# A change to a kernel

A Trainium2 kernel in raw Bass. Each change is traced through the code before it is run; then its result is given, and at the end why.

## The inputs

From the reference program:

~~~python
D_MODEL = 1024
BATCH = 1
SEQ = 256
DEPTH = 2
HEAD_DIM = 64
D_MIX = D_MODEL
RWKV_HEADS = (3 * D_MIX) // (8 * HEAD_DIM)
D_RWKV = RWKV_HEADS * HEAD_DIM
ATTN_HEADS = (3 * D_MIX) // (8 * HEAD_DIM)
D_ATTN = ATTN_HEADS * HEAD_DIM
D_CONV = D_MIX - D_RWKV - D_ATTN
DECAY_LORA = 32
ICLR_LORA = 32
GATE_LORA = 64
CONV_WIDTH = 31
DILATED_PATTERNS = ((128, 1), (512, 4), (2048, 16))
ATTN_BLOCK = 128
D_FF = 2816
NORM_EPS = 1e-6
RWKV_GN_EPS = 64e-5
CONV_LN_EPS = 1e-5
D_SHIFT = 3 * D_RWKV + DECAY_LORA + ICLR_LORA + GATE_LORA
D_IN = D_SHIFT + 3 * D_ATTN + 2 * D_CONV
DEPTH_2 = 1
GRID_W = 64
CTX_LEN = 256
ROPE_BASE = 10000.0
EPS = 1e-6
BLK = 128
A_HEADS = 8
A_KV_HEADS = 2
WINDOW = 128
SSM_HEADS = 16
SSM_HEADDIM = 64
SSM_INNER = SSM_HEADS * SSM_HEADDIM
SSM_GROUPS = 2
SSM_STATE = 128
SSM_CONV = 3
SSM_CHUNK = 128
SSM_BC = SSM_GROUPS * SSM_STATE
SSM_XBC = SSM_INNER + 2 * SSM_BC
C_HEADS = 8
C_KV_HEADS = 2
FFN_CONV = 3
A_Q_W = A_HEADS * HEAD_DIM
def setup_inputs(seed=0):
    out = dict(first_inputs(seed))
    for name, value in second_inputs(seed + 1).items():
        if name != "x":
            out[name + "_2"] = value
    return out
def setup_inputs(seed=0):
    import zlib
    import numpy as np
    out = dict(_drawn_inputs(seed))
    spreads = {}
    factors = {'rwkv_w2': 4.467,
     'rwkv_k_k': 3.731,
     'rwkv_ln_w': 2.791,
     'rwkv_ln_b': 6.896,
     'attn_q_norm': 5.808,
     'attn_k_norm': 5.654,
     'conv_dw_b': 3.348,
     'conv_ln_b': 7.238,
     'ctx_2': 5.66,
     'b_mod_2': 3.82,
     'norm1_2': 7.196,
     'norm2_2': 5.331,
     'a_sink_2': 8.0,
     'ssm_conv_b_2': 29.576,
     'ssm_D_2': 64.0,
     'ssm_norm_2': 8.0,
     'c_q_norm_2': 8.0,
     'c_k_norm_2': 8.0,
     'ffn_conv_b_2': 8.0}
    for name, (base, spread) in spreads.items():
        noise = np.random.default_rng([zlib.crc32(name.encode()), seed]).standard_normal(out[name].shape)
        drawn = base * np.exp(spread * noise) if base else spread * noise
        out[name] = jnp.asarray(drawn.astype(out[name].dtype))
    for name, factor in factors.items():
        out[name] = (out[name] * factor).astype(out[name].dtype)
    return out
~~~

## The kernel

This version passes the check below. Parts that the changes do not touch are left out, as marked.

~~~python
import math
from collections import namedtuple
from contextlib import ExitStack
import numpy as np
import concourse.bass as bass
import concourse.mybir as mybir
from concourse.alu_op_type import AluOpType as ALU
F32 = mybir.dt.float32
BF16 = mybir.dt.bfloat16
F32R = mybir.dt.float32r
ACT = mybir.ActivationFunctionType
AX = mybir.AxisListType
P = 128
T = 256
DM = 1024
KT = DM // P
FF = 2816
FT = FF // P
DEPTH = 2
HD = 64
NH = 6
# ... lines 22 to 24 left out
NPROB = 2 * NH
# ... lines 26 to 28 left out
LAYER_UNITS = 3 * FT // 2 + 12 + 4 + 4 + 3 * FT // 2
LAST_UNITS = 24 + 28 + 8 + 4 + 3 * FT // 2
NEG = -1.0e30
ARENA = 212832
# ... lines 33 to 41 left out
SP2, SP2_N = _columns([("c", 16), ("b_mod", 48), ("norm1", KT), ("norm2", KT), ("final", KT), ("conv_w", 36),
# ... lines 43 to 46 left out
CL, CL_N = _columns([("cum", 2 * P), ("strict", P), ("incl", P), ("level", 6 * P), ("first", P),
                     ("bias", NH * (P + T))])
CS, CS_N = _columns([("window", 2 * T), ("cos", T), ("sin", T), ("rot", P), ("fwd", 2 * T), ("bwd", 2 * T)])
# ... lines 50 to 55 left out
def constants():
# ... lines 57 to 83 left out
    cs = np.zeros((P, CS_N), np.float32)
# ... lines 85 to 91 left out
    rot = np.zeros((P, P))
# ... lines 93 to 128 left out
for _h in range(NH):
# ... lines 130 to 133 left out
def spread(*streams):
    out = []
    n = max(len(x) for x in streams)
    at = [0] * len(streams)
    for i in range(1, n + 1):
        for k, x in enumerate(streams):
            while at[k] < len(x) and at[k] * n < len(x) * i:
                out.append(x[at[k]])
                at[k] += 1
    return out
# ... lines 144 to 164 left out
            "q_sum": (s.qln, 10 * l + 5 * i + k + 2), "tokens": (s.tok_c, 8 * l + i + 1), "reach": (s.reach_c, 2 * l + i + 1),
            "apply": (s.oc, NH * l + i + 1), "join": (s.join_c, JT * l + i + 1), "center": (s.cv, 3 * l + 1),
            "variance": (s.csq, 2 * l + 2)}[name]
# ... lines 168 to 194 stand in the diff
SCAN = [("cb",)] + [("carry", i) for i in range(8)] + [("rows",)] + DIAG + [("gated",)] + [("y_turn", j) for j in range(KT)]
GATE_PROJ = [("gate_proj", i) for i in range(8, 32)]
SCAN_ORDER = spread(SCAN[:-9], GATE_PROJ) + SCAN[-9:]
SIGNALS = """loaded loaded_mix loaded_last loaded_wide zeroed out square norm_sum norm_root h hh hl hi lo gu sg hid down x
    pj ev rkv side own_v own_a lora sgw kk sgd a_t gate cum kln bin bon pack
    qln qn scm neg sc exp flip pt total oc join_c glu taps conv cv csq cmix
# ... lines 201 to 207 stand in the diff
Signals = namedtuple("Signals", SIGNALS + ["slot"])
def x_ready(s, n, part=3):
    if n < 3 * DEPTH + 1:
        l, k = divmod(n, 3)
        if n == 0:
            return s.loaded, 48
        return [(s.x, 8 * l - 3 + part), (s.x, 8 * l + 1 + part), (s.late_v, 4 * l + 1 + part)][k]
    return {7: (s.loaded, 48), 8: (s.wo_v, KT), 9: (s.x, 8 * DEPTH + 1)}[n]
def norm_bank(ps, n):
    return ps[0 if n in (2, 5) else 7]
# ... lines 218 to 220 left out
    def put(self, name, shape, dt=F32):
        t = self.nc.alloc_sbuf_tensor_at(name, shape, dt, offset=self.at)
        size = 4 if dt in (F32, F32R) else 2
        for n in shape[1:]:
            size *= n
        self.begin[name] = self.at
        self.at += (size + 31) // 32 * 32
        self.made[name] = t
        return t
def place(nc, ctx):
    base = (nc.sbuf_base + 31) // 32 * 32
    ctx.enter_context(nc.sbuf_tensor("arena", [P, ARENA // 4], F32))
# ... lines 233 to 317 left out
    half = NPROB * P * 4
# ... lines 319 to 341 left out
    r.put("nrm", [P, 2, 512])
    r.put("turned", [P, 2, T])
    r.put("b_prob", [P, 2, 2, 4 * P])
    r.put("b_prob_t", [P, 2, 4 * P])
    r.put("b_stat", [P, 2, 8])
    r.put("nsink", [P, 8])
    r.put("xc", [P, 2, DM])
    r.put("bc", [P, 2, 2 * P])
# ... lines 350 to 356 stand in the diff
    r.at = late
    r.put("ysT", [P, KT, T])
    r.put("gates", [P, 24, T])
    s3 = r.at
    r.put("y", [P, 2, DM])
    r.put("cbm", [P, 2, 2, 2 * T])
    r.put("xdt", [P, 2, 2, DM])
# ... lines 364 to 375 left out
    ps = [ctx.enter_context(nc.psum_tensor(f"ps{k}", [P, 512], F32)) for k in range(8)]
    return namedtuple("Buffers", [*out, "ring", "pl", "ps"])(*out.values(), ring, pl, ps)
def three(ap, n):
    return ap.rearrange("p (a b) -> p a b", a=n)
def wide(ap, shape):
    return ap.unsqueeze(1).to_broadcast(shape)
# ... lines 382 to 386 left out
    def one(self):
        self.n += 1
        return 1
# ... lines 390 to 419 left out
def sync_program(nc, b, s, w_layers, w_last):
    sp = nc.sync
    for u in range(DEPTH * LAYER_UNITS + LAST_UNITS):
# ... lines 423 to 425 left out
        src = w_layers[l, i, :, :] if l < DEPTH else w_last[u - DEPTH * LAYER_UNITS, :, :]
        sp.dma_start(b.ring[u % SLOTS][:, :], src).then_inc(s.slot[u % SLOTS], 16)
def landed(eng, s, u):
    eng.wait_ge(s.slot[u % SLOTS], 16 * (u // SLOTS + 1))
# ... lines 430 to 436 left out
def lanes(h):
    return slice(h % 2 * HD, h % 2 * HD + HD)
def halves(ap):
    return ap.rearrange("p j (t s) -> p j t s", t=2)
def column(ap, table, name):
    return ap[:, slice(*table[name])]
def tensor_program(nc, b, s):
    te, ps = nc.tensor, b.ps
    ident, heads, ones = (column(b.c0, C0, k) for k in ("ident", "heads", "ones"))
    def mm(out, lhsT, rhs, start=True, stop=True, group=False):
        return te.matmul(out, lhsT, rhs, start=start, stop=stop, skip_group_check=group)
# ... lines 448 to 484 left out
    def mixer(l):
# ... lines 486 to 576 left out
        def tokens(i):
# ... lines 578 to 582 left out
            for j in range(JT):
                src = (b.rkv[:, 7 + j, t_s], b.arp[:, j, ti, 0, :], b.bd[:, j, t_s], b.kd[:, j, t_s])[which]
# ... lines 585 to 752 left out
    def last():
# ... lines 754 to 780 left out
        def half(u, j):
            return three(b.ring[u % SLOTS][:, :], KT)[:, :, j * P:(j + 1) * P]
        def project(out, w, width):
            for k in range(KT):
                m = mm(out, w[:, k, :], b.hT[:, k, 0:width], start=k == 0, stop=k == KT - 1)
            return m
# ... lines 787 to 789 left out
        for j in range(2):
            project(ps[j][:, :], half(u, j), 2 * T).then_inc(s.lp, 1)
# ... lines 792 to 794 left out
        for ti in range(4):
            for k in range(KT):
                m = mm(ps[2 + ti][:, 0:2 * P], b.hT[:, k, ti * P:(ti + 1) * P], w[:, k, :], start=k == 0, stop=k == KT - 1)
            m.then_inc(s.lp, 1)
        for j in range(8):
            u = unit_of("q", DEPTH, j // 2)
            if j % 2 == 0:
# ... lines 802 to 862 stand in the diff
        def proj(*step, k=0):
            g = PROJ_AT[step, k]
# ... lines 865 to 886 stand in the diff
            bank = turn_bank(("turn", j))
            te.wait_ge(s.xc, j + 1)
            if j < 8:
                for ti in range(4):
                    m = te.transpose(bank[:, ti * P:(ti + 1) * P], b.cout[:, j % 2, ti // 2, (ti % 2) * P:(ti % 2 + 1) * P], ident)
            else:
# ... lines 893 to 905 stand in the diff
            bank = proj("cumsum")
            for g in range(2):
                for ti in range(2):
                    for d in range(2):
                        o = (2 * g + ti) * 32 + d * 16
                        for st in range(2):
                            mm(bank[:, o:o + 16], order[d][:, st, ti * P:(ti + 1) * P], b.da[:, 2 * g + st, d * 16:(d + 1) * 16], start=st == 0, stop=st == 1)
# ... lines 913 to 934 stand in the diff
        def gate_proj(i):
            bank = ps[4 if i % 2 == 0 else 7]
            if i >= 10:
                te.wait_ge(s.gpe, i - 1)
            u = unit_of("gates", DEPTH, (i - 8) // 2)
            if i % 2 == 0:
                landed(te, s, u)
            project(bank[:, 0:T], half(u, i % 2), T).then_inc(s.gp, 1)
# ... lines 943 to 947 left out
        def carry(i):
# ... lines 949 to 951 left out
            mm(ps[2 + i % 2][:, :], b.cT[:, g, ti * P:(ti + 1) * P], b.h0[:, d, g * 512:(g + 1) * 512]).then_inc(s.off, 1)
# ... lines 953 to 958 left out
        def diag(hd):
            if hd >= 2:
                te.wait_ge(s.lmv, hd - 1)
            mm(ps[5 + hd % 2][:, 0:T], ident[0:32, hd:hd + 1].to_broadcast([32, P]), b.arow2[:, hd // 16, :]).then_inc(s.dg, 1)
# ... lines 963 to 1032 left out
def scalar_program(nc, b, s, xT_in, ctxT_in, p_layers, p_wide, p_last, c0_in, cl_in, cs_in, out):
    sc, ps = nc.scalar, b.ps
    act = sc.activation
    own = Tally()
    EPS6, EPS12, EPSG, EPSC, ONE = (b.eps[:, k:k + 1] for k in range(5))
    def settle():
        sc.wait_ge(s.own_a, own.n)
# ... lines 1040 to 1048 left out
    def ffn(f, n):
        def split(kind, c):
            u, src, hi, _ = ffn_part(b, f, kind, c)
# ... lines 1052 to 1075 left out
    def mixer(l):
# ... lines 1077 to 1115 left out
        def cum(j):
            total = side("cum", j)[:, :].rearrange("p (t e s) -> p e t s", t=2, e=2)
# ... lines 1118 to 1138 left out
        def tokens(i):
            bank = side("tokens", i)
            ti, which = divmod(i, 4)
            if which == 1:
                sc.wait_ge(s.first, 3 * l + 3)
                dst, src = b.mb[:, ti:NPROB:2, 0:HD], three(bank[:, 0:NH * HD], NH)
            else:
                dst, src = (b.vtk, None, b.btok, b.ktok)[which][:, ti, :], bank[:, 0:NH * HD]
# ... lines 1147 to 1162 left out
        def soft(h):
# ... lines 1164 to 1168 left out
            act(b.prob[:, d, P:P + T], b.prob[:, d, P:P + T], ACT.Exp, bias=b.stat[:, d, 3:4], scale=1.0,
                accum_out=b.stat[:, d, 5:6]).then_inc(s.exp, 1)
# ... lines 1171 to 1193 left out
        def variance():
            bank = side("variance")
            act(b.rstd[:, :], bank[:, 0:T], ACT.Sqrt, bias=EPSC, scale=1.0 / (2 * P)).then_inc(s.csq, 1)
        def normal():
            for j in range(2):
                sc.wait_ge(s.cv, 3 * l + j + 2)
                act(b.mixT[:, 2 * JT + j, :], b.cc[:, j, :], ACT.Silu, bias=col("cln_b")[:, j:j + 1]).then_inc(s.cmix, 1)
        def solve(i):
            sc.wait_ge(s.solve, JT * l + i + 1)
            act(b.xi[:, 4 * i:4 * i + 4, :], three(ps[i][:, :], 4), ACT.Copy).then_inc(s.solve_c, 1)
        def carry_in(j):
# ... lines 1205 to 1208 left out
            for p in range(2):
                src = ps[4][lanes(p), 0:384].rearrange("p (c j v) -> p c j v", c=2, j=JT)
                act(b.states[lanes(p), 0:3:2, :, p * HD:(p + 1) * HD], src, ACT.Copy).then_inc(s.carry_c, 1)
        def y_norm(ti):
# ... lines 1213 to 1215 left out
            act(b.ystat[:, ti, 2, :], b.ystat[:, ti, 1, :], ACT.Ln, bias=EPSG, scale=1.0 / HD).then_inc(s.own_a, own.one())
            settle()
            act(b.ystat[:, ti, 3, :], b.ystat[:, ti, 2, :], ACT.Exp, scale=-0.5).then_inc(s.yq, 1)
# ... lines 1219 to 1225 left out
    def last():
        act(b.sc[:, :], column(b.pp, SP2, "c"), ACT.Silu).then_inc(s.sc_silu, 1)
        for u in range(24):
# ... lines 1229 to 1231 left out
            act(b.mrows[:, u % 2, :], ps[1 + u % 4][0:2, 0:T], ACT.Copy).then_inc(s.mod_row, 1)
# ... lines 1233 to 1237 left out
        for i in range(14):
            sc.wait_ge(s.lp, i + 1)
            bank = ps[i % 6]
            if i < 2:
                e = act(b.kr[:, i, :], bank[:, :], ACT.Copy)
            elif i < 6:
                e = act(b.vt2[:, i - 2, :], bank[:, 0:2 * P], ACT.Copy)
            else:
                e = act(b.q8[:, i - 6, :], bank[:, 0:T], ACT.Copy)
            e.then_inc(s.lpe, 1)
# ... lines 1248 to 1289 stand in the diff
                sc.wait_ge(s.xfl, j + 1)
                act(b.xs[:, :, j * P:(j + 1) * P], three(ps[7][:, :], 4)[:, 0:2, :], ACT.Copy)
                act(b.xc[:, :, j * P:(j + 1) * P], three(ps[7][:, :], 4)[:, 2:4, :], ACT.Copy).then_inc(s.xev, 1)
            elif j < 10:
                sc.wait_ge(s.xc, j + 1)
                act(b.bT[:, j - 8, :], b.cout[:, d, 0, :], ACT.Copy)
                sc.wait_ge(s.xfl, j + 1)
                act(b.bc[:, :, (j - 8) * P:(j - 7) * P], three(ps[7][:, 0:T], 2), ACT.Copy).then_inc(s.xev, 1)
# ... lines 1298 to 1325 stand in the diff
        def gate_proj(i):
            sc.wait_ge(s.gp, i + 1)
            bank = ps[4 if i % 2 == 0 else 7]
            act(b.gates[:, i - 8, :], bank[:, 0:T], ACT.Copy).then_inc(s.gpe, 1)
        def diag(hd):
            sc.wait_ge(s.lmv, hd + 1)
            act(b.lm[:, hd % 2, :, :], b.lm[:, hd % 2, :, :], ACT.Exp).then_inc(s.lme, 1)
        def gated():
            sc.wait_ge(s.gpe, 8)
            act(b.zs[:, :, :], b.zs[:, :, :], ACT.Silu).then_inc(s.zsilu, 1)
            sc.wait_ge(s.yz, 1)
            for ti in range(2):
                act(b.zs[:, ti, :], b.y[:, ti, :], ACT.Square, accum_out=b.st4[:, ti:ti + 1]).then_inc(s.own_a, own.one())
            settle()
            act(b.st4[:, 2:4], b.st4[:, 0:2], ACT.Sqrt, bias=EPS6, scale=1.0 / DM).then_inc(s.yrt, 1)
# ... lines 1341 to 1344 left out
        sc.wait_ge(s.gpe, 32)
        for br in range(3):
            part = b.gates[:, br * KT:(br + 1) * KT, :]
            act(part, part, ACT.Sigmoid).then_inc(s.gsig, 1)
# ... lines 1349 to 1351 left out
    sc.dma_start(b.cr[:, :], cl_in[:, 0:CL["bias"][0]]).then_inc(s.loaded_mix, 16)
    sc.dma_start(b.bias[:, :], cl_in[:, slice(*CL["bias"])]).then_inc(s.loaded_mix, 16)
    sc.dma_start(b.pl[1][:, :], p_layers[1, :, :]).then_inc(s.loaded_mix, 16)
    sc.dma_start(b.pw[:, :], p_wide[0, :, :]).then_inc(s.loaded_wide, 16)
    sc.dma_start(b.pp[:, :], p_last).then_inc(s.loaded_mix, 16)
# ... lines 1357 to 1372 left out
    sc.dma_start(b.cs[:, :], cs_in).then_inc(s.loaded_last, 16)
# ... lines 1374 to 1383 left out
def vector_program(nc, b, s):
    ve, ps = nc.vector, b.ps
    tt, ts, stt, reduce = ve.tensor_tensor, ve.tensor_scalar, ve.scalar_tensor_tensor, ve.tensor_reduce
    own = Tally()
    def settle():
        ve.wait_ge(s.own_v, own.n)
    def norm(n, dst, src, g, shift=None, each=None):
# ... lines 1391 to 1404 left out
    def ffn(f, n, src, g, shift=None):
# ... lines 1406 to 1412 left out
        def conv_tile(c):
            pad, total = b.fpad[:, c % 2, :], b.fsum[:, c % 2, :]
# ... lines 1415 to 1444 left out
    def mixer(l):
# ... lines 1446 to 1510 left out
        both = b.cr[:, CL["strict"][0]:CL["incl"][1]]
        level = [b.cr[:, CL["level"][0] + k * P:CL["level"][0] + (k + 1) * P] for k in range(6)]
        ident, first_mask = column(b.c0, C0, "ident"), column(b.cr, CL, "first")
# ... lines 1514 to 1538 left out
        def right(k, i):
# ... lines 1540 to 1547 left out
            part = blocks(b.yi[:, q, :].rearrange("p q c -> p (q c)"), w, 1)
            e = tt(part, ps[i][:, 0:4 * CH].rearrange("p (b s) -> p b s", s=w), part, ALU.add)
            if k < 5:
                part = blocks(b.xi[:, q, :].rearrange("p q c -> p (q c)"), w, 0)
                e = tt(part, ps[i][:, 4 * CH:8 * CH].rearrange("p (b s) -> p b s", s=w), part, ALU.add)
            e.then_inc(s.right_v, 1)
        def q_scale(w):
            src = b.qk[:, w * JT:(w + 1) * JT, :]
# ... lines 1556 to 1626 left out
        def y_norm(ti):
            y3 = three(ps[ti][:, 0:NH * HD], NH)
            yc3 = three(b.yc[:, ti, :], NH)
            total, var, rstd = (b.ystat[:, ti, k, :] for k in (0, 1, 3))
# ... lines 1631 to 1640 left out
            tt(yc3, yc3, rstd.unsqueeze(2).to_broadcast(cell), ALU.mult).then_inc(s.yn, 1)
# ... lines 1642 to 1662 left out
    def col2(name):
        return column(b.pp, SP2, name)
    gate1, gate2 = b.mod[:, 16:24], b.mod[:, 40:48]
    def last():
        ve.wait_ge(s.sc_silu, 1)
        for i in range(8):
            u = unit_of("mod", DEPTH, 9 + 2 * i)
            w = three(b.ring[u % SLOTS][:, :], KT)
            total = b.summed[:, i % 2, :]
# ... lines 1672 to 1674 left out
            ts(total, w[:, 0, :], b.sc[:, 0:1], None, ALU.mult).then_inc(s.own_v, own.one())
# ... lines 1676 to 1683 left out
        tt(b.mod[:, :], mod_ps[:, :, 0], col2("b_mod"), ALU.add)
        tt(b.cmod[:, :], mod_ps[:, 0:16, 1], col2("b_mod")[:, 0:16], ALU.add).then_inc(s.own_v, own.one())
        settle()
        stt(b.scale_x[:, :], b.mod[:, 8:16], 1.0, col2("norm1"), ALU.add, ALU.mult)
        stt(b.scale_c[:, :], b.cmod[:, 8:16], 1.0, col2("norm1"), ALU.add, ALU.mult)
        stt(b.scale_2[:, :], b.mod[:, 32:40], 1.0, col2("norm2"), ALU.add, ALU.mult).then_inc(s.mods, 1)
        ve.wait_ge(s.mods, 1)
        norm(6, b.hT[:, :, 0:T], b.xT, b.scale_x, b.mod[:, 0:8])
# ... lines 1692 to 1745 stand in the diff
            ve.wait_ge(s.xpad, j + 1)
            if j >= 2:
                ve.wait_ge(s.xev, j - 1)
            ts(total, b.cpad[:, d, :, 1:T + 1], cw[1], col2("conv_b")[:, j:j + 1], ALU.mult, ALU.add).then_inc(s.own_v, own.one())
            settle()
            stt(total, b.cpad[:, d, :, 0:T], cw[0], total, ALU.mult, ALU.add).then_inc(s.own_v, own.one())
            settle()
# ... lines 1753 to 1761 stand in the diff
            ve.wait_ge(s.ssm_a, 1)
            ts(u_, e_, 2.0, None, ALU.add).then_inc(s.own_v, own.one())
            settle()
            ve.reciprocal(u_, u_).then_inc(s.own_v, own.one())
# ... lines 1766 to 1770 left out
            ts(l_, e_, 1.0 / 15, None, ALU.mult).then_inc(s.own_v, own.one())
            for n in (13, 11, 9, 7, 5, 3):
                settle()
                stt(l_, l_, 1.0 / n, e_, ALU.add, ALU.mult).then_inc(s.own_v, own.one())
            settle()
            stt(l_, l_, 1.0, u_, ALU.add, ALU.mult).then_inc(s.own_v, own.one())
            settle()
            ts(l_, l_, 2.0, None, ALU.mult).then_inc(s.own_v, own.one())
            settle()
            stt(dt_f, dt_f, 0.0, l_, ALU.max, ALU.add).then_inc(s.own_v, own.one())
# ... lines 1781 to 1787 stand in the diff
            for ti in range(2):
                e = tt(b.dec[:, ti, :], proj_bank("cumsum")[:, 128:160], b.acs[:, 2 + ti, :], ALU.subtract)
# ... lines 1790 to 1809 stand in the diff
        def cb():
            for g in range(2):
                ve.wait_ge(s.cb, g + 1)
                for d, mask in enumerate(("fwd", "bwd")):
                    tt(b.cbm[:, d, g, :], ps[g][:, :], column(b.cs, CS, mask), ALU.mult)
# ... lines 1815 to 1821 left out
        def carry(i):
# ... lines 1823 to 1825 left out
            tt(three(b.off[:, :], 8), three(ps[2 + i % 2][:, :], 8),
               b.eac[:, ti, d * 16 + g * 8:d * 16 + (g + 1) * 8].unsqueeze(2).to_broadcast([P, 8, HD]), ALU.mult).then_inc(s.off_v, 1)
# ... lines 1828 to 1844 left out
        def gated():
# ... lines 1846 to 1854 left out
            tt(b.y[:, :, :], b.y[:, :, :], b.zs[:, :, :], ALU.mult).then_inc(s.yz, 1)
            ve.wait_ge(s.yrt, 1)
            ve.reciprocal(b.st4[:, 2:4], b.st4[:, 2:4]).then_inc(s.own_v, own.one())
# ... lines 1858 to 1915 left out
def build(nc, xT_in, ctxT_in, w_layers, w_last, p_layers, p_wide, p_last, c0_in, cl_in, cs_in, out):
    ctx = ExitStack()
# ... lines 1918 to 1944 left out
def kernel(**inputs):
# ... lines 1946 to 1957 left out
        def put(name, v):
            p[:v.shape[0], slice(*LP[name])] = v
# ... lines 1960 to 1968 left out
        put("qn", np.tile(a["attn_q_norm"][l], 2)[:, None])
        put("kn", np.tile(a["attn_k_norm"][l], 2)[:, None])
# ... lines 1971 to 1981 left out
    for n, width in (("a_q", 512), ("a_k", 128), ("a_v", 128), ("z", 1024), ("xbc", 1536), ("dt", 32), ("c_q", 512),
                     ("c_k", 128), ("c_v", 128), ("gates", 3072)):
# ... lines 1984 to 2006 left out
    put2("qn", np.tile(b["c_q_norm"], 2)[:, None])
    put2("kn", np.tile(b["c_k_norm"], 2)[:, None])
# ... lines 2009 to 2012 left out
    c0, cl, cs = constants()
# ... lines 2014 to 2024 left out
~~~

## The check

Each version is built for the chip and then run in the instruction-level simulator with its race detector on. The run must end, and the outputs must be finite and agree with the reference within bounds. A version can fail by a data race, a semaphore race, a deadlock, NaN or inf, wrong values, a read of memory that it has not written, or a refusal by the build. The simulator fills memory that was never written with NaN and refuses most reads of bytes that still belong to an earlier tile.

## Change 1, to the kernel above

~~~diff
--- before.py
+++ after.py
@@ -168,27 +168,49 @@
 def rot_taken(s, l, g):
     name, i, w = ROT_LIST[g]
     return (s.pairs_v, 12 * l + 2 * i + w + 1) if name == "pair" else (s.lowc, 6 * l + 2 * i + w + 1)
-GRID = [("grid_norm", i) for i in range(5)] + [("rope", j) for j in range(10)] + [("b_score", 0)]
-for _h in range(16):
-    GRID += ([("b_score", _h + 1)] if _h < 15 else []) + [("b_flip", _h), ("b_apply", _h)] + ([("b_join", _h // 2)] if _h % 2 else [])
-SSM = []
+ROPES = [8, 0, 1, 2, 3, 9, 4, 5, 6, 7]
+EXTRA = {0: ("rope", 1), 1: ("grid_norm", 0), 2: ("rope", 2), 3: ("grid_norm", 1), 4: ("rope", 3), 5: ("grid_norm", 2), 6: ("rope", 9),
+         7: ("grid_norm", 3), 8: ("rope", 4), 9: ("grid_norm", 4), 10: ("rope", 5), 11: ("rope", 6), 12: ("rope", 7)}
+UNITS = 32
+FILL = [[("dt", 2)], [("dt", 3)]]
+FILL += [[("xbc", j, q)] for j in range(12) for q in range(4)] + [[("z", i, q)] for i in range(8) for q in range(2)]
 for _j in range(12):
-    SSM += [("xbc", _j), ("turn", _j)]
-SSM += [("z", 0), ("dt",), ("z", 1), ("softplus",), ("z", 2), ("cumsum",), ("z", 3), ("xbc_silu",), ("z", 4), ("ctx_state", 0),
-        ("z", 5), ("ctx_state", 1), ("z", 6), ("z", 7)]
-BOTH_ORDER = spread(GRID, SSM)
-PROJ_USES = {"xbc": 1, "z": 1, "dt": 1, "cumsum": 1, "ctx_state": 2}
-PROJ_LIST = [(step, k) for step in BOTH_ORDER for k in range(PROJ_USES.get(step[0], 0))]
+    FILL[4 * _j + 6].append(("pad", _j))
+    FILL[4 * _j + 7].append(("taps3", _j))
+    FILL[4 * _j + 9].append(("turn", _j))
+FILL[2].append(("dt_end",))
+FILL[4].append(("softplus",))
+FILL[8].append(("cumsum",))
+FILL[9].append(("cum_end",))
+FILL[55].append(("silu", 0))
+FILL[56] += [("xw", 0), ("xw", 1)]
+FILL[57] += [("ctx", 0), ("ctx", 1), ("h0", 0), ("silu", 1)]
+FILL[60] += [("xw", 2), ("xw", 3)]
+FILL[61] += [("ctx", 2), ("ctx", 3), ("h0", 1)]
+BOTH_ORDER = [("rope", 8), ("dt", 0), ("rope", 0), ("dt", 1), ("b_score", 0)]
+_left = list(FILL)
+for _u in range(UNITS):
+    BOTH_ORDER += ([("b_score", _u + 1)] if _u + 1 < UNITS else []) + _left.pop(0) + [("b_flip", _u)] + _left.pop(0)
+    BOTH_ORDER += ([("b_apply", _u - 1)] if _u else []) + ([EXTRA[_u]] if _u in EXTRA else [])
+    BOTH_ORDER += [("b_join", _u // 4 - 1)] if _u and _u % 4 == 1 and _u > 4 else []
+BOTH_ORDER += [step for group in _left[:1] for step in group] + [("b_apply", UNITS - 1)] + [step for group in _left[1:] for step in group] + [("b_join", 7)]
+PROJ_LIST = []
+for _step in BOTH_ORDER:
+    if (_step[0] in ("xbc", "z") and _step[2] == 0) or _step in (("dt", 0), ("cumsum",)):
+        PROJ_LIST.append((_step, 0))
+    elif _step in (("ctx", 0), ("ctx", 2)):
+        PROJ_LIST += [(_step, 0), (_step, 1)]
 PROJ_AT = {use: g for g, use in enumerate(PROJ_LIST)}
 def proj_taken(s, g):
     (name, *args), k = PROJ_LIST[g]
     i = args[0] if args else 0
-    return {"xbc": (s.xpad, i + 1), "z": (s.gpe, i + 1), "dt": (s.ssm_v, 1), "cumsum": (s.ssm_v, 4), "ctx_state": (s.h0, 2 * i + k + 1)}[name]
-TURN_LIST = [step for step in BOTH_ORDER if (step[0] == "turn" and step[1] < 10) or step[0] == "b_join"]
+    return {"xbc": (s.xpad, i + 1), "z": (s.gpe, i + 1), "dt": (s.ssm_v, 1), "cumsum": (s.ssm_v, 4), "ctx": (s.h0, i + k + 1)}[name]
+TURN_LIST = [step for step in BOTH_ORDER if (step[0] == "turn" and step[1] < 10) or step[0] in ("b_join", "rope", "grid_norm")]
 TURN_AT = {step: g for g, step in enumerate(TURN_LIST)}
 def turn_taken(s, g):
     name, i = TURN_LIST[g]
-    return (s.xev, i + 1) if name == "turn" else (s.b_join, i + 1)
+    return {"turn": (s.xev, i + 1), "b_join": (s.b_join, i + 1), "rope": (s.rope, ROPES.index(i) + 1 if name == "rope" else 0),
+            "grid_norm": (s.grt, 2 * i + 2)}[name]
 DIAG = [("diag", 0)]
 for _h in range(32):
     DIAG += ([("diag", _h + 1)] if _h < 31 else []) + [("diag_sum", _h)]
@@ -201,7 +223,7 @@
     pairs pairs_v lowm lowc first left_v left left_c right right_v tok_c reach_c
     solve solve_c carry carry_c cleared mt reads reads_v next st_v y_mm yc yq yvar yn yt ymix late late_v
     sc_silu mod mod_row mod_flip mod_sum mods
-    lp lpe gsq gnm grt gn rot rope b_sm b_neg b_exp b_flip b_pt b_pt_v b_om b_oc b_turn b_join
+    lp lpe gsq gnm grt gn rot rope b_sm b_neg b_exp b_flip b_pt b_pt_v b_om b_oc b_turn b_join recip
     xp xpad xc xfl xev dt_mm ssm_v ssm_a acs_mm silu xw h0_mm h0
     gp gpe cb off off_v arow_mm arow dg lmv lme lmm ds zsilu yz yrt yn_last yfl yst gsig mg mg_v mt_last wo wo_v
     cpad csum""".split()
@@ -350,7 +372,7 @@
     r.put("cpad", [P, 2, 2, T + 2])
     r.put("cout", [P, 2, 2, T])
     r.put("dtmp", [P, 3, 128])
-    r.put("xw", [P, DM])
+    r.put("xw", [P, 2, DM])
     r.put("acoef", [P, 32])
     r.put("dec", [P, 2, 32])
     ends.append(r.at)
@@ -802,61 +824,54 @@
                 landed(te, s, u)
             te.wait_ge(s.lpe, j + 1)
             project(ps[j % 6][:, 0:T], half(u, j % 2), T).then_inc(s.lp, 1)
-        def grid_norm(i):
-            te.wait_ge(s.gsq, i + 1)
-            if i == 0:
-                te.wait_ge(s.lpe, 14)
-            if i >= 2:
-                te.wait_ge(s.grt, i - 1)
-            width = 2 * T if i == 0 else T
-            mm(ps[i % 2][:, 0:width], heads, b.nrm[:, i % 2, 0:width]).then_inc(s.gnm, 1)
-        def rope(j):
-            src = b.q8[:, j, :] if j < 8 else b.kr[:, j - 8, 0:T]
-            if j == 0:
-                te.wait_ge(s.grt, 5)
-            if j >= 4:
-                te.wait_ge(s.gn, 5)
-            if j >= 2:
-                te.wait_ge(s.rope, j - 1)
-            mm(ps[j % 2][:, 0:T], column(b.cs, CS, "rot"), src).then_inc(s.rot, 1)
-        def b_score(h):
-            if h == 0:
-                te.wait_ge(s.rope, 10)
-            else:
-                te.wait_ge(s.b_exp, h)
-            br, j, r = h // 8, h // 2, lanes(h)
-            for ti in range(2):
-                if br == 0:
-                    mm(ps[ti][:, 0:T], ident, column(b.cs, CS, "window")[:, ti * T:(ti + 1) * T], start=True, stop=False, group=True)
-                m = mm(ps[ti][:, :], b.q8[r, j, ti * P:(ti + 1) * P], b.kr[r, br, :], start=br == 1, stop=True, group=True)
-            m.then_inc(s.b_sm, 1)
-        def b_flip(h):
-            te.wait_ge(s.b_exp, h + 1)
-            if h:
-                te.wait_ge(s.b_pt, h)
-                te.wait_ge(s.b_pt_v, h)
-            for ti in range(2):
-                for kt in range(4):
-                    m = te.transpose(ps[2 + ti][:, kt * P:(kt + 1) * P], b.b_prob[:, h % 2, ti, kt * P:(kt + 1) * P], ident)
-            m.then_inc(s.b_flip, 1)
-        def b_apply(h):
-            te.wait_ge(s.b_pt, h + 1)
-            te.wait_ge(s.b_pt_v, h + 1)
-            if h:
-                te.wait_ge(s.b_oc, h)
-            o = h // 8 * P + h % 2 * HD
-            for ti in range(2):
-                for kt in range(4):
-                    m = mm(ps[4][:, ti * HD:(ti + 1) * HD], b.b_prob_t[:, ti, kt * P:(kt + 1) * P], b.vt2[:, kt, o:o + HD], start=kt == 0, stop=kt == 3)
-            m.then_inc(s.b_om, 1)
+        te.wait_ge(s.lpe, 14)
         def turn_bank(step):
             g = TURN_AT[step]
             if g:
                 te.wait_ge(*turn_taken(s, g - 1))
             return ps[7]
+        def grid_norm(i):
+            bank = turn_bank(("grid_norm", i))
+            te.wait_ge(s.gsq, i + 1)
+            width = T if i else 2 * T
+            mm(bank[:, 0:width], heads, b.nrm[:, i % 2, 0:width]).then_inc(s.gnm, 1)
+        def rope(j):
+            src = b.q8[:, j, :] if j < 8 else b.kr[:, j - 8, 0:T]
+            bank = turn_bank(("rope", j))
+            if j == 9:
+                te.wait_ge(s.gn, 1)
+            elif 4 <= j < 8:
+                te.wait_ge(s.gn, j - 2)
+            mm(bank[:, 0:T], column(b.cs, CS, "rot"), src).then_inc(s.rot, 1)
+        def b_score(u):
+            h, ti = divmod(u, 2)
+            br, j, r = h // 8, h // 2, lanes(h)
+            te.wait_ge(s.rope, max(ROPES.index(j), ROPES.index(8 + br)) + 1)
+            if u >= 2:
+                te.wait_ge(s.b_exp, u - 1)
+            if br == 0:
+                mm(ps[ti][:, 0:T], ident, column(b.cs, CS, "window")[:, ti * T:(ti + 1) * T], start=True, stop=False, group=True)
+            mm(ps[ti][:, :], b.q8[r, j, ti * P:(ti + 1) * P], b.kr[r, br, :], start=br == 1, stop=True, group=True).then_inc(s.b_sm, 1)
+        def b_flip(u):
+            h, ti = divmod(u, 2)
+            te.wait_ge(s.b_exp, u + 1)
+            if h:
+                te.wait_ge(s.b_pt_v if ti else s.b_pt, h)
+            for kt in range(4):
+                m = te.transpose(ps[2 + ti][:, kt * P:(kt + 1) * P], b.b_prob[:, h % 2, ti, kt * P:(kt + 1) * P], ident)
+            m.then_inc(s.b_flip, 1)
+        def b_apply(u):
+            h, ti = divmod(u, 2)
+            te.wait_ge(s.b_pt_v if ti else s.b_pt, h + 1)
+            if u:
+                te.wait_ge(s.b_oc, u)
+            o = h // 8 * P + h % 2 * HD
+            for kt in range(4):
+                m = mm(ps[4][:, ti * HD:(ti + 1) * HD], b.b_prob_t[:, ti, kt * P:(kt + 1) * P], b.vt2[:, kt, o:o + HD], start=kt == 0, stop=kt == 3)
+            m.then_inc(s.b_om, 1)
         def b_join(j):
             bank = turn_bank(("b_join", j))
-            te.wait_ge(s.b_oc, 2 * j + 2)
+            te.wait_ge(s.b_oc, 4 * j + 4)
             for ti in range(2):
                 m = te.transpose(bank[:, ti * P:(ti + 1) * P], b.b_otok[:, ti, j * P:(j + 1) * P], ident)
             m.then_inc(s.b_turn, 1)
@@ -865,22 +880,29 @@
             if g >= 2:
                 te.wait_ge(*proj_taken(s, g - 2))
             return ps[5 + g % 2]
-        def xbc(j):
+        banks = {}
+        def xbc(j, q):
             u = unit_of("xbc", DEPTH, j // 2)
-            if j % 2 == 0:
-                landed(te, s, u)
-            if j == 0:
-                te.wait_ge(s.lpe, 14)
-            project(proj("xbc", j)[:, :], half(u, j % 2), 2 * T).then_inc(s.xp, 1)
-        def z_proj(i):
+            if q == 0:
+                banks["xbc"] = proj("xbc", j, 0)
+                if j % 2 == 0:
+                    landed(te, s, u)
+            w = half(u, j % 2)
+            for k in (2 * q, 2 * q + 1):
+                m = mm(banks["xbc"][:, :], w[:, k, :], b.hT[:, k, :], start=k == 0, stop=k == KT - 1)
+            if q == 3:
+                m.then_inc(s.xp, 1)
+        def z_proj(i, q):
             u, ti = unit_of("z", DEPTH, i // 2), i % 2
-            bank = proj("z", i)
-            if ti == 0:
-                landed(te, s, u)
+            if q == 0:
+                banks["z"] = proj("z", i, 0)
+                if ti == 0:
+                    landed(te, s, u)
             w = three(b.ring[u % SLOTS][:, :], KT)
-            for k in range(KT):
-                m = mm(bank[:, 0:T], b.hT[:, k, ti * P:(ti + 1) * P], w[:, k, :], start=k == 0, stop=k == KT - 1)
-            m.then_inc(s.gp, 1)
+            for k in range(4 * q, 4 * q + 4):
+                m = mm(banks["z"][:, 0:T], b.hT[:, k, ti * P:(ti + 1) * P], w[:, k, :], start=k == 0, stop=k == KT - 1)
+            if q:
+                m.then_inc(s.gp, 1)
         def turn(j):
             if j >= 10:
                 return
@@ -893,13 +915,14 @@
                 for ti in range(2):
                     m = te.transpose(bank[:, ti * P:(ti + 1) * P], b.cout[:, j % 2, 1, ti * P:(ti + 1) * P], ident)
             m.then_inc(s.xfl, 1)
-        def dt_proj():
+        def dt_proj(ti):
             w = three(column(b.pp, SP2, "w_dt"), KT)
-            bank = proj("dt")
-            for ti in range(4):
-                for k in range(KT):
-                    m = mm(bank[:, ti * 32:(ti + 1) * 32], b.hT[:, k, ti * P:(ti + 1) * P], w[:, k, :], start=k == 0, stop=k == KT - 1)
-            m.then_inc(s.dt_mm, 1)
+            if ti == 0:
+                banks["dt"] = proj("dt", 0)
+            for k in range(KT):
+                m = mm(banks["dt"][:, ti * 32:(ti + 1) * 32], b.hT[:, k, ti * P:(ti + 1) * P], w[:, k, :], start=k == 0, stop=k == KT - 1)
+            if ti == 3:
+                m.then_inc(s.dt_mm, 1)
         order = [three(column(b.cs, CS, k), 2) for k in ("fwd", "bwd")]
         def cumsum():
             te.wait_ge(s.ssm_v, 2)
@@ -913,22 +936,22 @@
             for st in range(2):
                 m = mm(bank[:, 128:160], ones, b.da[:, 2 + st, :], start=st == 0, stop=st == 1)
             m.then_inc(s.acs_mm, 1)
-        def ctx_state(d):
-            if d == 0:
-                te.wait_ge(s.silu, 2)
-            banks = [proj("ctx_state", d, k=g) for g in range(2)]
-            for ti in range(2):
-                te.wait_ge(s.xw, 2 * d + ti + 1)
-                for g in range(2):
-                    m = mm(banks[g][:, :], b.bc[:, ti, g * P:(g + 1) * P], b.xw[:, g * 512:(g + 1) * 512], start=ti == 0, stop=ti == 1)
-                m.then_inc(s.h0_mm, 1)
+        def ctx(n):
+            d, ti = divmod(n, 2)
+            if ti == 0:
+                banks["ctx"] = [proj("ctx", n, k=g) for g in range(2)]
+            te.wait_ge(s.silu, 2)
+            te.wait_ge(s.xw, n + 1)
+            for g in range(2):
+                m = mm(banks["ctx"][g][:, :], b.bc[:, ti, g * P:(g + 1) * P], b.xw[:, ti, g * 512:(g + 1) * 512], start=ti == 0, stop=ti == 1)
+            m.then_inc(s.h0_mm, 1)
         both = {"grid_norm": grid_norm, "rope": rope, "b_score": b_score, "b_flip": b_flip, "b_apply": b_apply, "b_join": b_join,
-                "xbc": xbc, "z": z_proj, "turn": turn, "dt": dt_proj, "cumsum": cumsum, "ctx_state": ctx_state}
+                "xbc": xbc, "z": z_proj, "turn": turn, "dt": dt_proj, "cumsum": cumsum, "ctx": ctx}
         for name, *args in BOTH_ORDER:
             if name in both:
                 both[name](*args)
         te.wait_ge(s.b_join, 8)
-        te.wait_ge(s.b_exp, 16)
+        te.wait_ge(s.b_exp, 32)
         te.wait_ge(s.h0, 4)
         te.wait_ge(s.silu, 5)
         te.wait_ge(s.gpe, 8)
@@ -1248,42 +1271,46 @@
         def grid_norm(i):
             src, width = (b.q8[:, 3 + i, :], T) if i else (b.kr[:, 1, :], 2 * T)
             buf = b.nrm[:, i % 2, 0:width]
-            if i == 0:
-                sc.wait_ge(s.lpe, 14)
             if i >= 2:
                 sc.wait_ge(s.gn, i - 1)
+            sc.wait_ge(s.lpe, 14)
             act(buf, src, ACT.Square).then_inc(s.gsq, 1)
             sc.wait_ge(s.gnm, i + 1)
-            act(buf, ps[i % 2][:, 0:width], ACT.Sqrt, bias=EPS6, scale=1.0 / HD).then_inc(s.grt, 1)
-        def b_score(h):
+            act(buf, ps[7][:, 0:width], ACT.Ln, bias=EPS6, scale=1.0 / HD).then_inc(s.grt, 1)
+            sc.wait_ge(s.grt, 2 * i + 1)
+            act(buf, buf, ACT.Exp, scale=-0.5).then_inc(s.grt, 1)
+        def b_score(u):
+            h, ti = divmod(u, 2)
             d = h % 2
-            neg = b.b_stat[:, d, 2:4]
-            sc.wait_ge(s.b_neg, h + 1)
-            if h >= 2:
-                sc.wait_ge(s.b_flip, h - 1)
-                sc.wait_ge(s.b_oc, h - 1)
-            for ti in range(2):
-                e = act(b.b_prob[:, d, ti, :], ps[ti][:, :], ACT.Exp, bias=neg[:, ti:ti + 1], scale=HD ** -0.5, accum_out=b.b_stat[:, d, 4 + ti:5 + ti])
+            neg = b.b_stat[:, d, 2 + ti:3 + ti]
+            sc.wait_ge(s.b_neg, u + 1)
+            if u >= 4:
+                sc.wait_ge(s.b_flip, u - 3)
+                sc.wait_ge(s.b_oc, u - 3)
+            e = act(b.b_prob[:, d, ti, :], ps[ti][:, :], ACT.Exp, bias=neg, scale=HD ** -0.5, accum_out=b.b_stat[:, d, 4 + ti:5 + ti])
             if h < 8:
-                e = act(b.b_stat[:, d, 6:8], neg, ACT.Exp, bias=column(b.pp, SP2, "sink")[:, h:h + 1])
+                e = act(b.b_stat[:, d, 6 + ti:7 + ti], neg, ACT.Exp, bias=column(b.pp, SP2, "sink")[:, h:h + 1])
             e.then_inc(s.b_exp, 1)
-        def b_flip(h):
-            sc.wait_ge(s.b_flip, h + 1)
-            if h:
-                sc.wait_ge(s.b_om, h)
+        def b_flip(u):
+            h, ti = divmod(u, 2)
+            if ti:
+                return
+            sc.wait_ge(s.b_flip, u + 1)
+            if u >= 2:
+                sc.wait_ge(s.b_om, u - 1)
             act(b.b_prob_t[:, 0, :], ps[2][:, :], ACT.Copy).then_inc(s.b_pt, 1)
         def b_join(j):
             sc.wait_ge(s.b_turn, j + 1)
             act((b.yaT if j < 4 else b.ygT)[:, j % 4, :], ps[7][:, 0:T], ACT.Copy).then_inc(s.b_join, 1)
         def proj_bank(*step, k=0):
             return ps[5 + PROJ_AT[step, k] % 2]
-        def xbc(j):
+        def pad(j):
             sc.wait_ge(s.xp, j + 1)
             if j >= 2:
                 sc.wait_ge(s.xc, j - 1)
             else:
                 sc.wait_ge(s.zeroed, DEPTH + 2)
-            act(b.cpad[:, j % 2, :, 1:T + 1], three(proj_bank("xbc", j)[:, :], 2), ACT.Copy).then_inc(s.xpad, 1)
+            act(b.cpad[:, j % 2, :, 1:T + 1], three(proj_bank("xbc", j, 0)[:, :], 2), ACT.Copy).then_inc(s.xpad, 1)
         def turn(j):
             d = j % 2
             if j < 8:
@@ -1298,28 +1325,30 @@
             else:
                 sc.wait_ge(s.xc, j + 1)
                 act(b.cT[:, j - 10, :], b.cout[:, d, 0, :], ACT.Copy).then_inc(s.xev, 1)
-        def z_proj(i):
+        def z_proj(i, q):
+            if q == 0:
+                return
             sc.wait_ge(s.gp, i + 1)
-            act(b.zs[:, i % 2, i // 2 * T:(i // 2 + 1) * T], proj_bank("z", i)[:, 0:T], ACT.Copy).then_inc(s.gpe, 1)
-        def dt_proj():
+            act(b.zs[:, i % 2, i // 2 * T:(i // 2 + 1) * T], proj_bank("z", i, 0)[:, 0:T], ACT.Copy).then_inc(s.gpe, 1)
+        def dt_end():
             sc.wait_ge(s.ssm_v, 1)
             act(b.dtmp[:, 0, :], b.dtmp[:, 0, :], ACT.Exp, scale=-1.0).then_inc(s.ssm_a, 1)
             act(b.acoef[:, :], column(b.pp, SP2, "a_log"), ACT.Exp).then_inc(s.ssm_a, 1)
-        def cumsum():
+        def cum_end():
             sc.wait_ge(s.ssm_v, 4)
             act(b.dec[:, :, :], b.dec[:, :, :], ACT.Exp).then_inc(s.ssm_a, 1)
             sc.wait_ge(s.ssm_v, 3)
             act(b.eac[:, :, :], b.acs[:, :, :], ACT.Exp).then_inc(s.ssm_a, 1)
-        def xbc_silu():
+        def silu(part):
             sc.wait_ge(s.xev, 12)
-            for part in (b.xc, b.bc, b.bT, b.cT, b.xs):
-                act(part[:, :, :], part[:, :, :], ACT.Silu).then_inc(s.silu, 1)
-        def ctx_state(d):
+            for t in ((b.xc, b.bc), (b.bT, b.cT, b.xs))[part]:
+                act(t[:, :, :], t[:, :, :], ACT.Silu).then_inc(s.silu, 1)
+        def h0(d):
             sc.wait_ge(s.h0_mm, 2 * d + 2)
             for g in range(2):
-                act(b.h0[:, d, g * 512:(g + 1) * 512], proj_bank("ctx_state", d, k=g)[:, :], ACT.Copy).then_inc(s.h0, 1)
-        both = {"grid_norm": grid_norm, "b_score": b_score, "b_flip": b_flip, "b_join": b_join, "xbc": xbc, "z": z_proj, "turn": turn,
-                "dt": dt_proj, "cumsum": cumsum, "xbc_silu": xbc_silu, "ctx_state": ctx_state}
+                act(b.h0[:, d, g * 512:(g + 1) * 512], proj_bank("ctx", 2 * d, k=g)[:, :], ACT.Copy).then_inc(s.h0, 1)
+        both = {"grid_norm": grid_norm, "b_score": b_score, "b_flip": b_flip, "b_join": b_join, "pad": pad, "z": z_proj, "turn": turn,
+                "dt_end": dt_end, "cum_end": cum_end, "silu": silu, "h0": h0}
         for name, *args in BOTH_ORDER:
             if name in both:
                 both[name](*args)
@@ -1692,54 +1721,55 @@
         norm(7, b.hT[:, :, T:2 * T], b.ctxT, b.scale_c, b.cmod[:, 0:8])
         def grid_norm(i):
             src, width = (b.q8[:, 3 + i, :], T) if i else (b.kr[:, 1, :], 2 * T)
-            buf = b.nrm[:, i % 2, 0:width]
-            ve.wait_ge(s.grt, i + 1)
-            ve.reciprocal(buf, buf).then_inc(s.own_v, own.one())
-            settle()
-            stt(src, src, col2("qn" if i else "kn"), buf, ALU.mult, ALU.mult).then_inc(s.gn, 1)
+            ve.wait_ge(s.grt, 2 * i + 2)
+            stt(src, src, col2("qn" if i else "kn"), b.nrm[:, i % 2, 0:width], ALU.mult, ALU.mult).then_inc(s.gn, 1)
         def rope(j):
+            n = ROPES.index(j)
             src = b.q8[:, j, :] if j < 8 else b.kr[:, j - 8, 0:T]
-            ve.wait_ge(s.rot, j + 1)
-            if j >= 2:
-                ve.wait_ge(s.rope, j - 1)
-            if j == 0:
-                ve.wait_ge(s.gn, 5)
-            tt(b.turned[:, j % 2, :], ps[j % 2][:, 0:T], column(b.cs, CS, "sin"), ALU.mult)
+            ve.wait_ge(s.rot, n + 1)
+            if n >= 2:
+                ve.wait_ge(s.rope, n - 1)
+            if j == 9:
+                ve.wait_ge(s.gn, 1)
+            elif 4 <= j < 8:
+                ve.wait_ge(s.gn, j - 2)
+            tt(b.turned[:, n % 2, :], ps[7][:, 0:T], column(b.cs, CS, "sin"), ALU.mult)
             tt(src, src, column(b.cs, CS, "cos"), ALU.mult).then_inc(s.own_v, own.one())
             settle()
-            tt(src, src, b.turned[:, j % 2, :], ALU.add).then_inc(s.rope, 1)
-        def b_score(h):
-            mx, neg = (b.b_stat[:, h % 2, 2 * k:2 * k + 2] for k in range(2))
-            ve.wait_ge(s.b_sm, h + 1)
-            for ti in range(2):
-                e = reduce(mx[:, ti:ti + 1], ps[ti][:, :], AX.X, ALU.max)
-            e.then_inc(s.own_v, own.one())
-            settle()
-            if h >= 2:
-                ve.wait_ge(s.b_exp, h - 1)
+            tt(src, src, b.turned[:, n % 2, :], ALU.add).then_inc(s.rope, 1)
+        def b_score(u):
+            h, ti = divmod(u, 2)
+            mx, neg = (b.b_stat[:, h % 2, k + ti:k + ti + 1] for k in (0, 2))
+            ve.wait_ge(s.b_sm, u + 1)
+            reduce(mx, ps[ti][:, :], AX.X, ALU.max).then_inc(s.own_v, own.one())
+            settle()
+            if u >= 4:
+                ve.wait_ge(s.b_exp, u - 3)
             if h < 8:
                 ts(neg, mx, -HD ** -0.5, b.nsink[:, h:h + 1], ALU.mult, ALU.min).then_inc(s.b_neg, 1)
             else:
                 ts(neg, mx, -HD ** -0.5, None, ALU.mult).then_inc(s.b_neg, 1)
-        def b_flip(h):
-            ve.wait_ge(s.b_flip, h + 1)
-            if h:
-                ve.wait_ge(s.b_om, h)
-            ve.tensor_copy(b.b_prob_t[:, 1, :], ps[3][:, :]).then_inc(s.b_pt_v, 1)
-            total, e_sink = (b.b_stat[:, h % 2, 2 * k:2 * k + 2] for k in (2, 3))
-            ve.wait_ge(s.b_exp, h + 1)
+        def b_flip(u):
+            h, ti = divmod(u, 2)
+            if ti:
+                ve.wait_ge(s.b_flip, u + 1)
+                if u >= 2:
+                    ve.wait_ge(s.b_om, u - 1)
+                ve.tensor_copy(b.b_prob_t[:, 1, :], ps[3][:, :]).then_inc(s.b_pt_v, 1)
+            total, e_sink = (b.b_stat[:, h % 2, k + ti:k + ti + 1] for k in (4, 6))
+            ve.wait_ge(s.b_exp, u + 1)
             if h < 8:
                 tt(total, total, e_sink, ALU.add).then_inc(s.own_v, own.one())
                 settle()
-            ve.reciprocal(total, total).then_inc(s.own_v, own.one())
-        def b_apply(h):
-            total = b.b_stat[:, h % 2, 4:6]
-            ve.wait_ge(s.b_om, h + 1)
-            settle()
-            tt(b.b_otok[:, :, h * HD:(h + 1) * HD], three(ps[4][:, 0:P], 2), total.unsqueeze(2).to_broadcast([P, 2, HD]), ALU.mult).then_inc(s.b_oc, 1)
+            ve.reciprocal(total, total).then_inc(s.recip, 1)
+        def b_apply(u):
+            h, ti = divmod(u, 2)
+            ve.wait_ge(s.b_om, u + 1)
+            ve.wait_ge(s.recip, u + 1)
+            ts(b.b_otok[:, ti, h * HD:(h + 1) * HD], ps[4][:, ti * HD:(ti + 1) * HD], b.b_stat[:, h % 2, 4 + ti:5 + ti], None, ALU.mult).then_inc(s.b_oc, 1)
         def proj_bank(*step, k=0):
             return ps[5 + PROJ_AT[step, k] % 2]
-        def xbc(j):
+        def taps3(j):
             d = j % 2
             cw = [col2("conv_w")[:, 3 * j + k:3 * j + k + 1] for k in range(3)]
             total = b.cout[:, d, :, :]
@@ -1753,9 +1783,9 @@
             stt(total, b.cpad[:, d, :, 2:T + 2], cw[2], total, ALU.mult, ALU.add).then_inc(s.xc, 1)
         dt_f = b.dt[:, :, :].rearrange("p a b -> p (a b)")
         e_, u_, l_ = b.dtmp[:, 0, :], b.dtmp[:, 1, :], b.dtmp[:, 2, :]
-        def dt_proj():
+        def dt_end():
             ve.wait_ge(s.dt_mm, 1)
-            tt(b.dt[:, :, :], three(proj_bank("dt")[:, 0:128], 4), wide(col2("dt_bias"), [P, 4, 32]), ALU.add).then_inc(s.own_v, own.one())
+            tt(b.dt[:, :, :], three(proj_bank("dt", 0)[:, 0:128], 4), wide(col2("dt_bias"), [P, 4, 32]), ALU.add).then_inc(s.own_v, own.one())
             settle()
             stt(e_, dt_f, -1.0, dt_f, ALU.mult, ALU.max).then_inc(s.ssm_v, 1)
         def softplus():
@@ -1781,7 +1811,7 @@
             settle()
             ve.wait_ge(s.ssm_a, 2)
             stt(b.da[:, :, :], b.dt[:, :, :], -1.0, wide(b.acoef[:, :], [P, 4, 32]), ALU.mult, ALU.mult).then_inc(s.ssm_v, 1)
-        def cumsum():
+        def cum_end():
             ve.wait_ge(s.acs_mm, 1)
             ve.tensor_copy(b.acs[:, :, :], three(proj_bank("cumsum")[:, 0:128], 4)).then_inc(s.ssm_v, 1)
             ve.wait_ge(s.ssm_v, 3)
@@ -1790,20 +1820,20 @@
             e.then_inc(s.ssm_v, 1)
             ve.wait_ge(s.ssm_a, 3)
             tt(b.dec[:, :, :], b.dec[:, :, :], b.dt[:, 2:4, :], ALU.mult).then_inc(s.ssm_v, 1)
-        def ctx_state(d):
+        def xw(n):
+            d, ti = divmod(n, 2)
             ve.wait_ge(s.ssm_v, 5)
             ve.wait_ge(s.silu, 1)
-            for ti in range(2):
-                if d or ti:
-                    ve.wait_ge(s.h0_mm, 2 * d + ti)
-                tt(three(b.xw[:, :], 16), three(b.xc[:, ti, :], 16), b.dec[:, ti, d * 16:(d + 1) * 16].unsqueeze(2).to_broadcast([P, 16, HD]),
-                   ALU.mult).then_inc(s.xw, 1)
+            if d:
+                ve.wait_ge(s.h0_mm, n - 1)
+            tt(three(b.xw[:, ti, :], 16), three(b.xc[:, ti, :], 16), b.dec[:, ti, d * 16:(d + 1) * 16].unsqueeze(2).to_broadcast([P, 16, HD]),
+               ALU.mult).then_inc(s.xw, 1)
         ve.wait_ge(s.lpe, 14)
         ts(b.nsink[:, :], col2("sink"), -1.0, None, ALU.mult)
         ve.memset(b.cpad[:, :, :, :], 0.0).then_inc(s.zeroed, 1)
         ve.wait_ge(s.zeroed, DEPTH + 2)
-        both = {"grid_norm": grid_norm, "rope": rope, "b_score": b_score, "b_flip": b_flip, "b_apply": b_apply, "xbc": xbc, "dt": dt_proj,
-                "softplus": softplus, "cumsum": cumsum, "ctx_state": ctx_state}
+        both = {"grid_norm": grid_norm, "rope": rope, "b_score": b_score, "b_flip": b_flip, "b_apply": b_apply, "taps3": taps3, "dt_end": dt_end,
+                "softplus": softplus, "cum_end": cum_end, "xw": xw}
         for name, *args in BOTH_ORDER:
             if name in both:
                 both[name](*args)
~~~

### Trace

1. Hunks in order.
- Order tables: `ROPES`, `EXTRA`, `FILL`, new `BOTH_ORDER`, `PROJ_LIST`, `proj_taken`, and `turn_taken` covering rope and grid_norm.
- Signals: `recip` added.
- Space: `xw` becomes `[P, 2, DM]`.
- Tensor: one `lpe` 14 wait; rope and grid_norm move to ps[7]; attention works per unit u = 2h+ti; xbc, z, dt and ctx are split, on ps[5] and ps[6].
- Scalar: Ln/Exp replaces Sqrt, `grt` counts two per norm, new `pad`, `dt_end`, `cum_end`, `silu`, `h0`.
- Vector: no reciprocal in grid_norm, rope in `ROPES` order, per-unit attention, `recip`, `taps3`, `xw`.

2. Does the order table cover everything? `FILL` has 2+48+16 = 66 groups; 32 iterations pop 64, and the tail uses the last two, z(7,0) and z(7,1). xbc(j,q) sits at 2+4j+q, pad j at 4j+6, taps3 at 4j+7, turn at 4j+9 (53 for j=11). `silu` 0 is at 55, after turn 11. Rope steps come as 8,0, then 1,2,3,9,4,5,6,7, equal to `ROPES`, so `rot` and `rope` counts agree with `ROPES.index(j)+1`. Joins 0..6 come at u=5,9,...,29; join 0 needs `b_oc` 4, from apply 3 in iteration 4. Join 7 follows apply 31.

3. PSUM 5 and 6. Projection indices: dt 0 (ps5), xbc0 1 (ps6), xbc1 2, cumsum 3, xbc2 4, ..., xbc11 13, z0..z3 14..17, ctx0 18,19, z4 20, z5 21, ctx2 22,23, z6 24, z7 25. xbc1 waits `ssm_v` 1, issued after `settle()` has covered the read of the dt bank. cumsum waits `xpad` 1, from pad 0 in group 6, and is itself in group 8. z4 waits `h0` 1, z5 `h0` 2, z6 `h0` 3, z7 `h0` 4; `i + k + 1` with i = 0 or 2 gives exactly these. xbc3 waits `ssm_v` 4, the subtraction that reads cumsum's bank last. Every key exists: `("dt", 0)`, `("cumsum",)`, `("ctx", 2 * d)` with both k.

4. Can xbc2 deadlock? It waits for `xpad` 2, and pad 1 stands just after it in group 10. Scalar's earlier steps need only earlier tensor and vector steps, and pad 1 needs `xp` 2 from xbc(1,3) in group 9. Scalar therefore reaches pad 1 while tensor is parked, and the wait is met.

5. Open accumulations. xbc1 stays open in ps5 across cumsum, which writes ps6. A start flag clears bits over one bank, as the Trainium skill's PSUM page says, so another bank is harmless. The four dt groups and the two `b_apply` column groups each close before the next starts in their bank. ctx0 and ctx1 are adjacent, and no other matmul enters their banks between them.

6. ps[7]. Each user waits for its predecessor: rope by `s.rope`, incremented after the multiplication that reads the bank has been settled; grid_norm by `grt` 2i+2, after Ln at 2i+1; turn by `xev`; join by `b_join`. The first rope follows `lpe` 14, so the projections fed by the two norms have completed.

7. Rope and norm data. grid_norm 1 normalizes `q8[:, 4]`; rope 4 waits `gn` 2. Rope 7 waits `gn` 5, rope 9 `gn` 1 for `kr[:, 1]`. `nrm` slot i%2 is rewritten after `gn` i-1, which covers norm i-2. Ln reads the bank and overwrites `buf` after `gnm`; Exp waits for the Ln; vector multiplies after `grt` 2i+2. exp(-0.5 ln(v)) is the old reciprocal square root. `turned` now uses n%2 on both its write and its read.

8. Scores. Unit 0 waits rope 2 (indices 8→0, 0→1). Unit 16 has h=8, j=4, br=1, and waits rope 7, covering both rope 9 and rope 4. Rope 4 is in iteration 8 while score 16 is in iteration 15. Bank ps[ti] is rewritten by u after `b_exp` u-1, meaning unit u-2 has been read by scalar and, through `b_neg`, by vector.

9. Probability slots. Scalar unit u writes `b_prob[:, h%2, ti]`, last used by u-4; `b_flip` u-3 covers that transpose. `b_oc` u-3 covers the old total in column 4+ti. Vector rewrites neg after `b_exp` u-3. Unit 31 waits for 28 on all three, covering unit 27.

10. Transposed slots. For u=2 scalar waits `b_om` 1, apply 0; for u=3 vector waits `b_om` 2, apply 1. Tensor flips unit 2 after `b_pt` 1 and unit 3 after `b_pt_v` 1. For u=31 vector waits `b_om` 30, apply 29. ps[4] is one bank for both ti, so could apply u+1 write while vector reads u? `te.wait_ge(s.b_oc, u)` closes it.

11. Reciprocal. It no longer increments `own_v`, so a `settle()` right after it would not cover it. The Trainium skill's Vector page warns that a same-engine scalar operand can be read stale. `ve.wait_ge(s.recip, u + 1)` stands before the multiplication that reads it, and `recip` rises once per unit. The new `ts` has one PSUM input, an SBUF pointer scalar and an SBUF output, all legal on VectorE.

12. Convolution and dt. taps3 j waits `xpad` j+1 and `xev` j-1; turn j-2 is at 4j+1, ahead of it. pad j waits `xc` j-1. dt_end needs dt 3 in group 1 and sits in group 2. Scalar gives `ssm_a` 1,2 there and 3,4 in `cum_end`; vector produces `ssm_v` 3,4 before it waits for `ssm_a` 3, so there is no cycle.

13. Context state. xw 0,1 wait `silu` 1 and `ssm_v` 5. xw 2 rewrites slot 0 after `h0_mm` 1, xw 3 slot 1 after `h0_mm` 2. ctx n waits `xw` n+1 and `silu` 2. `h0(d)` waits `h0_mm` 2d+2. `silu` totals 2+3 = 5, as tensor asks at the end.

14. End of the phase and space. `b_exp` 32, `b_join` 8, `h0` 4, `gpe` 8 free all eight banks for the scan. Weight units are still consumed xbc first, then z, although the ring release lines are left out. `xw` grows by 4096 bytes a partition; the region's start, `late` and the arena test are left out, so no total can be formed. One extra semaphore on roughly 160 names stays below the 256 on the core, of which some are reserved.

15. Weighing. No printed line gives a race, a cycle or a wrong value. The riskiest new access is the reciprocal feeding a pointer scalar in `b_apply`, closed by `ve.wait_ge(s.recip, u + 1)`. Residual doubt lies in the unseen space accounting and ring releases. The forecast is a pass.

Verdict before the run: it passes the check (chance of passing: 84 in 100).

### Result

The version passed the check. It also gave the right result on a Trainium2 chip.

## Why change 1 passed

A near version failed with a data race:

~~~text
PsumBankConflict: PSUM bank conflict (core 0): DVE READ(ps4) and the earlier PE WRITE(ps4) both use PSUM bank 4, partitions 0-31, and nothing orders them: the earlier instruction is PE instruction #8315 and engine DVE is only synchronized with PE instructions through #8303.
Prior Instruction I-10048 :  PE Matmult wait:S[b_pt_v]>=1 out=[dt.float32@ps4_set+64:[[512, 128], [1, 64]]] in=[dt.float32@vt2_147_set:[[1024, 128], [1, 64]], dt.float32@b_prob_t_153_set+512:[[1024, 128], [1, 128]]] start_tensor_calc=True stop_tensor_calc=False tile_size=(128, 128) tile_position=(0, 0) 
[cut]
~~~

From that version to this one:

~~~diff
--- before.py
+++ after.py
@@ -864,6 +864,6 @@
             h, ti = divmod(u, 2)
             te.wait_ge(s.b_pt_v if ti else s.b_pt, h + 1)
-            if u >= 2:
-                te.wait_ge(s.b_oc, u - 1)
+            if u:
+                te.wait_ge(s.b_oc, u)
             o = h // 8 * P + h % 2 * HD
             for kt in range(4):
~~~

The riskiest place is `ps[4]`. Unit u writes columns `ti * HD` onward, so units 0 and 1 use disjoint columns (0 to 63 and 64 to 127) of one bank, and VectorE reads each half separately. Disjoint columns do not help: the Trainium skill's PSUM page says that two engines on one bank and quadrant at once collide, whatever the address.

The line that holds it is `te.wait_ge(s.b_oc, u)` under `if u:`. `b_oc` rises once per unit, on the `ts` that reads `ps[4]`, so TensorE starts unit u only after all earlier reads. In the other direction, `ve.wait_ge(s.b_om, u + 1)` orders the read after the unit's own matmuls.

The near version had `if u >= 2:` and `b_oc` at `u - 1`, which guards only the reuse of a half. Unit 1 then had no `b_oc` wait. The message names PE Matmult I-10048, with output `ps4_set+64` and `wait:S[b_pt_v]>=1`, which is unit 1's first matmul. The DVE read is not named by instruction; it is likely unit 0's `ts`. DVE was synchronized with PE only through #8303, before #8315. The rule comes from the skill page and the message together.

The trace in hindsight. The forecast was right. Step 10 decided it: it asked whether apply u+1 could write one bank during the read and closed it with `te.wait_ge(s.b_oc, u)`. Step 15 named the reciprocal as the riskiest access instead; the near run shows the bank was at least as exposed.

One false count, step 14: "roughly 160 names". `SIGNALS` prints 148 names with `recip`, besides `slot`.

Steps 14 and 15 left the space total and ring releases to omitted lines; the passing run settles both doubts.

To carry over. When a PSUM consumer is split into column halves of one bank and each read waits only for its own half's matmuls, check that each TensorE write waits for the other engine's read of the previous half, not only for the last read of the same columns.
